# A change to a kernel

A Trainium2 kernel in Tile for eight cores. Each change is traced through the code before it is run; then its result is given, and at the end why.

## The inputs

From the reference program:

~~~python
D_MODEL = 1024
BATCH = 1
SEQ = 1024
DEPTH = 1
CTX_LEN = 256
GRID_W = 64
EPS = 1e-6
N_MOD = 6
A_WIDTH = D_MODEL
A_GROUPS = 8
A_GROUP_DIM = A_WIDTH // A_GROUPS
A_CHUNK = 128
B_HEADS = 4
B_DK = D_MODEL // 2 // B_HEADS
B_DV = D_MODEL // B_HEADS
B_QK_WIDTH = B_HEADS * B_DK
B_V_WIDTH = B_HEADS * B_DV
GATE_RANK = 16
GATE_TEMP = 16.0
GLA_CHUNK = 64
D_FF = ((8 * D_MODEL // 3 + 255) // 256) * 256
IN_SIZES = (A_WIDTH, A_WIDTH, B_QK_WIDTH, B_QK_WIDTH, B_V_WIDTH, B_V_WIDTH,
            GATE_RANK, GATE_RANK, D_MODEL, D_MODEL)
kernel_name = "hybrid_gmlp_gla_diffusion_block"
_first_inputs = setup_float32
_narrow_inputs = setup_float32
~~~

The reference program's inputs, by name, type and shape, before any split over the cores:

~~~text
x: bfloat16 [1, 1024, 1024]
c: bfloat16 [1, 1024]
ctx: bfloat16 [1, 256, 1024]
c_ctx: bfloat16 [1024]
w_ada: bfloat16 [1, 1024, 6144]
b_ada: bfloat16 [1, 6144]
norm1_g: bfloat16 [1, 1024]
w_in: bfloat16 [1, 1024, 7200]
ln_v_g: bfloat16 [1, 1024]
ln_v_b: bfloat16 [1, 1024]
w_spatial: bfloat16 [1, 8, 128, 128]
b_spatial: bfloat16 [1, 8, 128]
w_alpha_f: bfloat16 [1, 16, 512]
b_alpha_f: bfloat16 [1, 512]
w_alpha_b: bfloat16 [1, 16, 512]
b_alpha_b: bfloat16 [1, 512]
gla_norm_g: bfloat16 [1, 1024]
w_branch_a: bfloat16 [1, 1024, 1024]
w_branch_b: bfloat16 [1, 1024, 1024]
w_out: bfloat16 [1, 1024, 1024]
norm2_g: bfloat16 [1, 1024]
w_ffn_in: bfloat16 [1, 1024, 5632]
w_ffn_out: bfloat16 [1, 2816, 1024]
final_norm_g: bfloat16 [1024]
~~~

## The kernel

This version passes the check below. Parts that the changes do not touch are left out, as marked.

~~~python
from contextlib import ExitStack
from concourse import mybir
import concourse.bass as bass
BF = mybir.dt.bfloat16
F32 = mybir.dt.float32
AF = mybir.ActivationFunctionType
ALU = mybir.AluOpType
AX = mybir.AxisListType
ALL8 = ("core_a", "core_b", "hbm")
GROUPS = [list(range(8))]
EPS = 1e-6
# ... lines 12 to 18 stand in the diff
        "c": (None, ALL8),
        "c_ctx": (ALL8,),
        "w_ada": (None, ALL8, None),
        "ln_v_g": (None, ALL8),
# ... lines 23 to 32 stand in the diff
    nc = tc.nc
    pid = nc.sync.partition_id()
    with (
        tc.sbuf_pool(name="const", bufs=1) as cp,
        tc.sbuf_pool(name="rot", bufs=2) as rp,
        tc.sbuf_pool(name="shared", bufs=1) as hp,
        tc.tile_pool(name="psum", bufs=1, space=bass.MemoryType.PSUM) as pp,
# ... lines 40 to 42 left out
    ):
        wp = stack.enter_context(tc.sbuf_pool(name="phase1", bufs=1, reuse_waits="tile"))
        bp = stackb.enter_context(tc.sbuf_pool(name="phase1b", bufs=1, reuse_waits="tile"))
        def mm_ps(name="mm", dt=F32, shape=(128, 512)):
            return pp.tile(list(shape), dt, name=name, tag="mm", bufs=3)
        xt = cp.tile([128, 1024], BF, name="xt")
        ct = wp.tile([32, 1024], BF, name="ct", tag="qT")
        cc = cp.tile([128, 2], BF, name="cc")
        wada = bp.tile([128, 2048], BF, name="wada", tag="hck")
# ... lines 52 to 57 stand in the diff
        nc.sync.dma_start(out=cc[:, 0:1], in_=ins["c"][0].unsqueeze(1))
        nc.sync.dma_start(out=xt[:], in_=ins["x"][0])
        nc.scalar.dma_start(out=cc[:, 1:2], in_=ins["c_ctx"][:].unsqueeze(1))
# ... lines 61 to 66 stand in the diff
        winv = bp.tile([128, 8, 384], BF, name="winv")
        winq = bp.tile([128, 8, 640], BF, name="winq")
        wv = ins["w_in"][0].rearrange("(k p) f -> p k f", p=128)
        hd = (pid // 2) * 128
        ow = pid * 128
        nc.sync.dma_start(out=wina[:], in_=wv[:, :, 5120:5152])
        nc.sync.dma_start(out=winv[:, :, 128:256], in_=wv[:, :, bass.ds(ow + 3072, 128)])
# ... lines 74 to 82 stand in the diff
        wfi, wfo = [], []
        si = ins["w_ffn_in"][0].rearrange("(k p) (two f) -> p k two f", p=128, two=2)
        so = ins["w_ffn_out"][0].rearrange("(f p) c -> p f c", p=128)
        def load_wfi(pool, after=None):
            j = len(wfi)
            n = fsizes[j]
            t = pool.tile([128, 8, 2, n * 128], BF, name=f"wfi{j}", tag=f"wfi{j % 5}")
            if after is not None:
                nc.gpsimd.tensor_copy(t[0:1, 0, 0, 0:1], after)
            for two in range(2):
                for h in range(2):
                    nc.sync.dma_start(out=t[:, 4 * h:4 * h + 4, two, :],
                                      in_=si[:, 4 * h:4 * h + 4, two, 512 * j:512 * j + n * 128])
            wfi.append(t)
        def load_wfo():
            j = len(wfo)
            n = (8, 8, 6)[j]
            t = hp.tile([128, n, 1024], BF, name=f"wfo{j}", tag=("w_branch_a", "w_branch_b", "w_out")[j])
# ... lines 101 to 103 left out
        def gated_loads(after):
            nc.gpsimd.tensor_copy(winv[0:1, 0, 0:1], after)
            nc.sync.dma_start(out=winv[:, :, 0:128], in_=wv[:, :, bass.ds(ow + 1024, 128)])
            for at, col in ((0, hd + 2048), (256, ow + 4096), (128, ow), (384, ow + 5152), (512, ow + 6176)):
                nc.sync.dma_start(out=winq[:, :, at:at + 128], in_=wv[:, :, bass.ds(col, 128)])
            nc.sync.dma_start(out=wada2[:], in_=ins["w_ada"][0][:, 2048:6144])
            nc.sync.dma_start(out=vec[56:64, :], in_=ins["norm2_g"][0].rearrange("(a b) -> a b", b=128))
            nc.sync.dma_start(out=vec[74:75, :], in_=ins["gla_norm_g"][:, :])
# ... lines 112 to 127 stand in the diff
        msuf = cp.tile([128, 2, 128], BF, name="msuf")
        mtot = cp.tile([128, 3], BF, name="mtot")
        nhalf = cp.tile([128, 8], F32, name="nhalf")
        ssx = cp.tile([128, 2], F32, name="ssx")
        nc.vector.memset(nhalf[:], -0.5)
        nc.gpsimd.affine_select(out=ident[:], in_=ones[:], pattern=[[-1, 128]], compare_op=ALU.is_equal,
                                fill=0.0, base=0, channel_multiplier=1)
        nc.gpsimd.affine_select(out=masks[:, 0, :], in_=ones[:], pattern=[[1, 128]], compare_op=ALU.is_ge,
# ... lines 136 to 145 stand in the diff
        def rsq(out, in_, scale):
            n = in_.shape[1]
            v = cp.tile([128, 8], F32, name="rsq_v", bufs=2)
            y = cp.tile([128, 8], F32, name="rsq_y", bufs=2)
            a = cp.tile([128, 8], F32, name="rsq_a", bufs=2)
            v, y, a = v[:, 0:n], y[:, 0:n], a[:, 0:n]
            nc.vector.tensor_scalar(v, in_, scale, EPS, op0=ALU.mult, op1=ALU.add)
            nc.vector.tensor_scalar(y.bitcast(mybir.dt.int32), v.bitcast(mybir.dt.int32), -0.5, 1597463007.0,
                                    op0=ALU.mult, op1=ALU.add)
            nc.vector.tensor_scalar(v, v, -0.5, None, op0=ALU.mult)
            for it in range(3):
# ... lines 157 to 164 stand in the diff
        hlm = wp.tile([128, 1024], BF, name="hlm", tag="e3")
        hc = bp.tile([128, 8, 256], BF, name="hc")
# ... lines 167 to 179 stand in the diff
            nc.vector.scalar_tensor_tensor(scrc[:], ct[:], 1.0, ct[:], op0=ALU.mult, op1=ALU.mult,
                                           accum_out=ssx[0:32, 1:2])
            powm(rsx[:, 0:1], ssx[:, 0:1], 1.0 / 1024)
            nc.vector.tensor_scalar(thc[:], thc[:], 0.5, 0.5, op0=ALU.mult, op1=ALU.add)
# ... lines 184 to 187 left out
            psa = mm_ps()
# ... lines 189 to 191 left out
            n0 = cl.remote_dma_broadcast_einops(ada1g[:], ada1[:], remote_sem=cl.sems[0], repeat="R p f -> S p R f")
# ... lines 193 to 196 left out
            n2 = cl.remote_dma_broadcast_einops(hl[:, :, 0:512], hlm[:, 0:512], remote_sem=cl.sems[2],
                                                repeat="R p f -> S p R f")
# ... lines 199 to 203 left out
            n1 = cl.remote_dma_broadcast_einops(hc[:], hcm[:].rearrange("p k t -> p (k t)"), remote_sem=cl.sems[1],
                                                repeat="R p f -> S p R f")
            n3 = cl.remote_dma_broadcast_einops(hl[:, :, 512:1024], hlm[:, 512:1024], remote_sem=cl.sems[3],
                                                repeat="R p f -> S p R f")
            nc.vector.tensor_scalar(msuf[:], masks[:], -1.0, 1.0, op0=ALU.mult, op1=ALU.add)
            nc.vector.tensor_copy(mcum[:], masks[:])
            nc.vector.tensor_scalar(mcum[0:64, 0, :], masks[0:64, 0, :], 1.0, None, op0=ALU.subtract)
            nc.vector.tensor_scalar(mcum[64:128, 1, :], masks[64:128, 1, :], 1.0, None, op0=ALU.subtract)
            nc.vector.memset(mtot[:], 1.0)
            nc.vector.memset(mtot[64:128, 0:1], 0.0)
            nc.vector.memset(mtot[0:64, 2:3], 0.0)
            psv = pp.tile([128, 128], BF, name="psv", tag="mm", bufs=3)
# ... lines 216 to 266 stand in the diff
        qT = wp.tile([128, 1024], BF, name="qT", tag="qT")
        def zbank(b0):
            ps = pp.tile([128, 512], F32, name="z", tag="kk", bufs=2)
            for i in range(2):
                nc.tensor.matmul(ps[:, i * 256:(i + 1) * 256], afab[:, (b0 + i) * 128:(b0 + i + 1) * 128], walpha[:],
                                 start=True, stop=True)
            nc.scalar.activation(la[:, b0:b0 + 2, :, :].rearrange("p a b c -> p (a b c)"), ps[:], AF.Softplus, scale=-1.0)
        ps = mm_ps()
        for k in range(8):
            nc.tensor.matmul(ps[0:32, 0:256], wina[:, k, :], hck[:, k, :], start=(k == 0), stop=(k == 7))
        nc.vector.tensor_copy(afab[0:32, 0:256], ps[0:32, 0:256])
        ps = mm_ps()
        for b in range(2):
            for k in range(8):
# ... lines 281 to 294 stand in the diff
                for k in range(8):
                    nc.tensor.matmul(ps[:, r2 * 256:(r2 + 1) * 256], hl4[:, 2 * p + r2, k, :], winv[:, k, 0:256],
                                     start=(k == 0), stop=(k == 7))
# ... lines 298 to 304 stand in the diff
                nc.tensor.matmul(tot[:, d, b, :], la[:, b, d, :], mtot[:, d:d + 2], start=True, stop=True)
        ee = cp.tile([128, 2, N_BLK, 2], F32, name="ee")
        nc.scalar.activation(ee[:], tot[:], AF.Exp, scale=-1.0 / 16)
        kst = [wp.tile([128, N_BLK, 128], BF, name=f"kst{d}") for d in range(2)]
        kk = wp.tile([128, 8, 128], BF, name="kkt", tag="kkt")
        def k_state(b0, bn):
            for d in range(2):
                ps = mm_ps()
                o = ps[:, 0:bn * 128].rearrange("p (b c) -> p b c", b=bn)
                nc.tensor.matmul(o, msuf[:, d, :], la[:, b0:b0 + bn, d, :], start=True, stop=True)
                nc.scalar.activation(kst[d][:, b0:b0 + bn, :], o, AF.Exp, scale=-1.0 / 16)
# ... lines 316 to 329 stand in the diff
        order = [list(range(10)), [1, 0] + list(range(9, 1, -1))]
        def gla_step(s):
            ps = pp.tile([128, 2, 128], F32, name="kk", tag="kk", bufs=2)
            if s < 9:
                for d in range(2):
                    b = order[d][s]
                    nc.tensor.matmul(ps[:, d, :], kst[d][:, b, :], vnat(b), start=True, stop=True)
            for d in range(2):
                b = order[d][s]
                if s >= 2:
                    mid = ee[:, d, b, d:d + 1]
                    nc.scalar.activation(sall[d][:, b - 2, :], tprev[d][:], AF.Copy, scale=mid)
                if s == 9:
                    continue
                t = rp.tile([128, 128], F32, name=f"T{d}", bufs=3)
                if s == 0:
                    nc.vector.tensor_copy(t[:], ps[:, d, :])
                else:
                    nc.vector.scalar_tensor_tensor(t[:], tprev[d][:], ee[:, d, b, 1 - d:2 - d], ps[:, d, :],
                                                   op0=ALU.mult, op1=ALU.add)
                tprev[d] = t
        qdec = [wp.tile([128, 1024], BF, name=f"qdec{d}", tag=f"e{d}") for d in range(2)]
        kinv = [wp.tile([128, 1024], BF, name=f"kinv{d}", tag=f"e{2 + d}") for d in range(2)]
        def decays(g):
            sl = slice(g * 512, (g + 1) * 512)
            for d in range(2):
                ps = mm_ps()
                for b in range(4):
                    nc.tensor.matmul(ps[:, b * 128:(b + 1) * 128], la[:, 2 + 4 * g + b, d, :], mcum[:, d, :],
                                     start=True, stop=True)
                nc.scalar.activation(qdec[d][:, sl], ps[:], AF.Exp, scale=-1.0 / 16)
                nc.scalar.activation(kinv[d][:, sl], ps[:], AF.Exp, scale=1.0 / 16)
                nc.vector.tensor_tensor(kinv[d][:, sl], kinv[d][:, sl], kT[:, sl], ALU.mult)
        def proj_q(n):
            sl = slice(n * 512, (n + 1) * 512)
# ... lines 365 to 371 stand in the diff
        ada2g = cp.tile([128, 8, 32], F32, name="ada2g")
        wspT = cp.tile([128, 128], BF, name="wspT")
        A2A = "R P S F -> S P R F"
        def gla_att(d, g):
            ps = mm_ps()
            p3 = ps[:].rearrange("p (a b) -> p a b", a=4)
            h0, h1 = (slice(0, 64), slice(64, 128)) if d == 0 else (slice(64, 128), slice(0, 64))
            for b in range(4):
# ... lines 380 to 382 left out
                nc.tensor.matmul(p3[h0, b, h0], kb[:, h0], qb[:, h0], start=True, stop=True)
                nc.tensor.matmul(p3[:, b, h1], kb, qb[:, h1], start=True, stop=True)
            gl = slice(4 * g, 4 * g + 4)
            for hp_, hf in ((h0, h0), (slice(0, 128), h1)):
                nc.vector.tensor_tensor(attm[d][hp_, gl, hf], p3[hp_, :, hf],
# ... lines 388 to 411 stand in the diff
        uT, sr, th = late[:, 0, :], late[:, 1, :], late[:, 2, :]
        vln = late[:, 3, :].rearrange("p (r c) -> p r c", r=8)
        osq = th
        a2g = [wp.tile([128, 8, 128], BF, name=f"a2g{i}", tag=("kT", "la")[i]) for i in range(2)]
        a2a = wp.tile([128, 8, 128], BF, name="a2a", tag="qT")
        braw = wp.tile([128, 1024], BF, name="braw", tag="kkt")
        def proj_r(n):
            ps = proj(winq[:, :, 256:384], 128, n)
            sl = slice(n * 512, (n + 1) * 512)
            nc.scalar.activation(th[:, sl], ps, AF.Tanh, scale=0.5)
            nc.vector.scalar_tensor_tensor(sr[:, sl], th[:, sl], 1.0, ps, op0=ALU.add, op1=ALU.mult)
        def proj_u(n):
            nc.scalar.activation(uT[:, n * 512:(n + 1) * 512], proj(winq[:, :, 128:256], 128, n), AF.Gelu)
        def proj_g(gi, n):
            ps = proj(winq[:, :, 384 + gi * 128:512 + gi * 128], 128, n)
            tg = rp.tile([128, 512], BF, name="tg")
            nc.scalar.activation(tg[:], ps, AF.Tanh, scale=0.5)
            nc.vector.tensor_scalar(a2g[gi][:, 4 * n:4 * n + 4, :], tg[:].rearrange("p (r t) -> p r t", r=4),
                                    0.5, 0.5, op0=ALU.mult, op1=ALU.add)
        def gla_o(g):
# ... lines 432 to 446 left out
            nc.vector.scalar_tensor_tensor(braw[:, sl], po[:], vecT[:, 74:75], sr[:, sl], op0=ALU.mult, op1=ALU.mult)
        pst = pp.tile([128, 8, 128], BF, name="pst2", tag="tp", bufs=1)
        nc.tensor.transpose(pst[:, 0, :], vec[:], ident[:])
        nc.tensor.transpose(pst[:, 1, :], wsp[:], ident[:])
        nc.vector.tensor_copy(vecT[:, 56:76], pst[:, 0, 56:76])
        nc.vector.tensor_copy(wspT[:], pst[:, 1, :])
        nc.vector.tensor_scalar(vecT[:, 74:75], vecT[:, 74:75], 0.5, None, op0=ALU.mult)
        mv = cp.tile([128, 8, 2], F32, name="mv")
        rsv = cp.tile([128, 8], F32, name="rsv")
        proj_r(0)
# ... lines 457 to 476 stand in the diff
        ssd = cp.tile([128, 8, 1], F32, name="ssd")
        sso = cp.tile([128, 8], F32, name="sso")
        bT = hp.tile([128, 8, 128], BF, name="bT")
        am2 = cp.tile([128, 32], F32, name="am2")
# ... lines 481 to 487 stand in the diff
            return dg
        def gate_row(i, h, dg):
# ... lines 490 to 546 stand in the diff
        wp = p2
        yT = wp.tile([128, 8, 128], BF, name="yT")
        ty = wp.tile([128, 8, 128], BF, name="ty", tag="m1")
        def branch(w, src, gate, out, g):
            ps = mm_ps()
            for m in range(4):
                mc = slice((4 * g + m) * 128, (4 * g + m + 1) * 128)
                for k in range(8):
                    nc.tensor.matmul(ps[:, m * 128:(m + 1) * 128], w[:, k, mc], src[:, k, :],
# ... lines 556 to 576 stand in the diff
        def residual(out, ps, sl, gate, res, name):
            t = p2.tile([128, 512], F32, name="tres", bufs=2)
            w = sl.stop - sl.start
            nc.vector.tensor_tensor(t[:, 0:w], ps, gate[:, sl], ALU.mult)
            nc.vector.tensor_tensor(out[:, sl], t[:, 0:w], res[:, sl], ALU.add)
        for i, (c0, c1) in enumerate(((0, 512), (512, 768), (768, 1024))):
            sl = slice(c0, c1)
            po = pp.tile([128, 512], F32, name="po2", tag="o", bufs=2)
            for k in range(8):
# ... lines 586 to 591 stand in the diff
        xn2 = wp.tile([128, 1024], BF, name="xn2", tag="m1")
        nc.vector.tensor_scalar(xn2[:, 0:512], x1[:, 0:512], r2[:, 0:1], None, op0=ALU.mult)
        nc.scalar.activation(xn2[:, 512:1024], x1[:, 512:1024], AF.Copy, scale=r2[:, 0:1])
        h2 = wp.tile([128, 8, 128], BF, name="h2", tag="m0")
        pst = [pp.tile([128, 4, 128], BF, name=f"psh{i}", tag="mm", bufs=3) for i in range(2)]
        for k in range(8):
            nc.tensor.transpose(pst[k // 4][:, k % 4, :], xn2[:, k * 128:(k + 1) * 128], ident[:])
        for k in range(8):
            ps = pst[k // 4][:, k % 4, :]
            if k < 4:
                nc.vector.tensor_scalar(h2[:, k, :], ps, gs2[:, k:k + 1], am2[:, 8 + k:9 + k], op0=ALU.mult, op1=ALU.add)
            else:
                nc.scalar.activation(h2[:, k, :], ps, AF.Identity, scale=gs2[:, k:k + 1], bias=am2[:, 8 + k:9 + k])
        mid = wp.tile([128, 22, 128], BF, name="mid")
        for j in range(6):
            n = fsizes[j]
            pg = mm_ps()
            pa = pp.tile([128, 512], F32, name="pa", tag="o", bufs=2)
            for two, dst in ((1, pg), (0, pa)):
                for f in range(n):
                    for k in range(8):
# ... lines 613 to 620 stand in the diff
                load_wfo()
                nc.sync.dma_start(out=fgb[:], in_=ins["final_norm_g"][:].partition_broadcast(128))
            sg = p2.tile([128, 512], BF, name="sg", bufs=2)
            nc.scalar.activation(sg[:, 0:n * 128], pg[:, 0:n * 128], AF.Silu)
            nc.vector.tensor_tensor(mid[:, 4 * j:4 * j + n, :].rearrange("p a b -> p (a b)"), pa[:, 0:n * 128],
                                    sg[:, 0:n * 128], ALU.mult)
# ... lines 627 to 637 stand in the diff
                po = pp.tile([128, 512], F32, name="acc", tag="kk", bufs=2)
                for f in range(22):
                    nc.tensor.matmul(po[:, 0:c1 - c0], mid[:, f, :], wfo[f // 8][:, f % 8, sl],
                                     start=(f == 0), stop=(f == 21))
                residual(x2, po[:, 0:c1 - c0], sl, gb[1], x1, "b")
                nc.scalar.activation(scr2[:, 0:c1 - c0], x2[:, sl], AF.Square, accum_out=ss3[:, i:i + 1])
# ... lines 644 to 655 stand in the diff
                nc.scalar.activation(pall[:, r, :], pall[:, r, :], AF.Copy, scale=r3g[:, r, 0:1])
            else:
                nc.vector.tensor_scalar(pall[:, r, :], pall[:, r, :], r3g[:, r, 0:1], None, op0=ALU.mult)
            nc.sync.dma_start(out=ov[:, r, :], in_=pall[:, r, :])
~~~

## The check

Each version is built for the chip and then run in the instruction-level simulator with its race detector on. The run must end, and the outputs must be finite and agree with the reference within bounds. A version can fail by a data race, a semaphore race, a deadlock, NaN or inf, wrong values, a read of memory that it has not written, or a refusal by the build. The simulator fills memory that was never written with NaN and refuses most reads of bytes that still belong to an earlier tile. Tile gives a tile its slot at its first write; tiles of one tag take their slots in the order in which the code first writes them, while other ready work may be reordered; a deadlock over slots is found when the kernel is built.

## Change 1, to the kernel above

~~~diff
--- before.py
+++ after.py
@@ -12,7 +12,6 @@
 N_LAT = 8
 N_BLK = 10
 def input_shard_spec():
-    heads = ("core_a", "core_b")
     return {
         "x": (None, ALL8, None),
         "ctx": (None, ALL8, None),
@@ -23,10 +22,6 @@
         "ln_v_b": (None, ALL8),
         "w_spatial": (None, ALL8, None, None),
         "b_spatial": (None, ALL8, None),
-        "w_alpha_f": (None, None, heads),
-        "w_alpha_b": (None, None, heads),
-        "b_alpha_f": (None, heads),
-        "b_alpha_b": (None, heads),
         "gla_norm_g": (None, ALL8),
     }
 def kernel(tc, ins, outs):
@@ -52,6 +47,7 @@
         wada2 = wp.tile([128, 4096], BF, name="wada2", tag="t8")
         vec = cp.tile([128, 128], BF, name="vec")
         walpha = cp.tile([33, 256], BF, name="walpha")
+        walls = cp.tile([33, 4, 2, 128], BF, name="walls")
         ones = cp.tile([128, 128], BF, name="ones")
         warm = cp.tile([128, 1], BF, name="warm")
         nc.vector.memset(ones[:], 1.0)
@@ -61,6 +57,7 @@
         nc.scalar.dma_start(out=ct[:], in_=ins["ctx"][0])
         nc.sync.dma_start(out=wada[:], in_=ins["w_ada"][0][:, 0:2048])
         nc.scalar.activation(warm[:], ones[:, 0:1], AF.Tanh)
+        nc.vector.memset(walls[:], 0.0)
         nc.vector.memset(walpha[:], 0.0)
         nc.vector.memset(vec[:], 0.0)
         wina = bp.tile([128, 8, 32], BF, name="wina")
@@ -74,9 +71,12 @@
         nc.sync.dma_start(out=winv[:, :, 256:384], in_=wv[:, :, bass.ds(hd + 2560, 128)])
         nc.sync.dma_start(out=vec[0:8, :], in_=ins["norm1_g"][0].rearrange("(a b) -> a b", b=128))
         nc.sync.dma_start(out=vec[8:56, :], in_=ins["b_ada"][0].rearrange("(a b) -> a b", b=128))
+        for d, (w, b) in enumerate((("w_alpha_f", "b_alpha_f"), ("w_alpha_b", "b_alpha_b"))):
+            nc.sync.dma_start(out=walpha[16 * d:16 * d + 16, 128 * d:128 * d + 128], in_=ins[w][0][:, bass.ds(hd, 128)])
+            nc.sync.dma_start(out=walpha[32:33, 128 * d:128 * d + 128], in_=ins[b][:, bass.ds(hd, 128)])
         lngb = cp.tile([128, 2, 128], BF, name="lngb")
         wsp = cp.tile([128, 128], BF, name="wsp")
-        bsp = cp.tile([1, 4, 128], BF, name="bsp")
+        bsp = cp.tile([1, 128], BF, name="bsp")
         wbig = {}
         fgb = cp.tile([128, 1024], BF, name="fgb")
         fsizes = [4, 4, 4, 4, 4, 2]
@@ -112,16 +112,17 @@
             nc.sync.dma_start(out=lngb[:, 0, :], in_=ins["ln_v_g"][0].partition_broadcast(128))
             nc.sync.dma_start(out=lngb[:, 1, :], in_=ins["ln_v_b"][0].partition_broadcast(128))
             nc.sync.dma_start(out=wsp[:], in_=ins["w_spatial"][0, 0])
-            for i in range(4):
-                nc.sync.dma_start(out=bsp[:, i, :], in_=ins["b_spatial"][0])
-            for nm in ("w_branch_a", "w_branch_b", "w_out"):
+            nc.sync.dma_start(out=bsp[:], in_=ins["b_spatial"][0])
+            load_big("w_branch_a")
+            load_big("w_branch_b")
+        def load_big(nm, after=None):
                 t = hp.tile([128, 8, 1024], BF, name=nm, tag=nm)
                 src = ins[nm][0].rearrange("(k p) f -> p k f", p=128)
+                if after is not None:
+                    nc.gpsimd.tensor_copy(t[0:1, 0, 0:1], after)
                 for h in range(4):
                     nc.sync.dma_start(out=t[:, 2 * h:2 * h + 2, :], in_=src[:, 2 * h:2 * h + 2, :])
                 wbig[nm] = t
-            load_wfi(hp)
-            load_wfi(hp)
         ident = cp.tile([128, 128], BF, name="ident")
         masks = cp.tile([128, 2, 128], BF, name="masks")
         mcum = cp.tile([128, 2, 128], BF, name="mcum")
@@ -136,10 +137,9 @@
                                 fill=0.0, base=0, channel_multiplier=-1)
         nc.gpsimd.affine_select(out=masks[:, 1, :], in_=ones[:], pattern=[[-1, 128]], compare_op=ALU.is_ge,
                                 fill=0.0, base=0, channel_multiplier=1)
-        nc.gpsimd.dma_start(out=walpha[0:16, 0:128], in_=ins["w_alpha_f"][0])
-        nc.gpsimd.dma_start(out=walpha[16:32, 128:256], in_=ins["w_alpha_b"][0])
-        nc.gpsimd.dma_start(out=walpha[32:33, 0:128], in_=ins["b_alpha_f"][:, :])
-        nc.gpsimd.dma_start(out=walpha[32:33, 128:256], in_=ins["b_alpha_b"][:, :])
+        for d, (w, b) in enumerate((("w_alpha_f", "b_alpha_f"), ("w_alpha_b", "b_alpha_b"))):
+            nc.gpsimd.dma_start(out=walls[16 * d:16 * d + 16, :, d, :], in_=ins[w][0].rearrange("p (h c) -> p h c", h=4))
+            nc.gpsimd.dma_start(out=walls[32:33, :, d, :], in_=ins[b].rearrange("p (h c) -> p h c", h=4))
         def powm(out, in_, scale):
             nc.vector.tensor_scalar(out, in_, scale, EPS, op0=ALU.mult, op1=ALU.add)
             nc.gpsimd.tensor_tensor(out, out, nhalf[0:out.shape[0], 0:out.shape[1]], ALU.pow)
@@ -157,8 +157,7 @@
                 nc.vector.tensor_tensor(a, y, y, ALU.mult)
                 nc.vector.tensor_tensor(a, a, v, ALU.mult)
                 nc.vector.scalar_tensor_tensor(out if it == 2 else y, a, 1.5, y, op0=ALU.add, op1=ALU.mult)
-        afab = wp.tile([33, 1280], BF, name="afab", tag="afab")
-        attm = [wp.tile([128, 8, 128], BF, name=f"attm{d}") for d in range(2)]
+        afab = wp.tile([33, 384], BF, name="afab")
         ada1 = cp.tile([128, 32], F32, name="ada1")
         ada1g = cp.tile([128, 8, 32], F32, name="ada1g")
         hcm = cp.tile([128, 8, 32], BF, name="hcm")
@@ -167,13 +166,16 @@
         hl = bp.tile([128, 8, 1024], BF, name="hl")
         vecT = cp.tile([128, 128], F32, name="vecT")
         scr = wp.tile([128, 1024], BF, name="scr", tag="e0")
-        scrc = wp.tile([32, 1024], BF, name="scrc", tag="la")
+        scrc = wp.tile([32, 1024], BF, name="scrc", tag="kkt")
         xn = wp.tile([128, 1024], BF, name="xn", tag="e1")
         cn = wp.tile([32, 1024], BF, name="cn", tag="e2")
         rsx = cp.tile([128, 2], F32, name="rsx")
         sil = cp.tile([128, 2], BF, name="sil")
         thc = cp.tile([128, 2], F32, name="thc")
-        with tc.collective(replica_groups=GROUPS, shared_outs=[ada1g[:], hc[:], hl[:]], sems=4) as cl:
+        la = wp.tile([128, N_BLK, 2, 128], BF, name="la", tag="la")
+        lao = wp.tile([128, 4, 2, 256], BF, name="lao", tag="attm")
+        hom = wp.tile([128, 8, 128], BF, name="hom", tag="e1")
+        with tc.collective(replica_groups=GROUPS, shared_outs=[ada1g[:], hc[:], hl[:], la[:, 2:10]], sems=5) as cl:
             nc.vector.memset(afab[32:33, :], 1.0)
             nc.scalar.activation(scr[:], xt[:], AF.Square, accum_out=ssx[:, 0:1])
             nc.scalar.activation(thc[:], cc[:], AF.Tanh, scale=0.5)
@@ -216,51 +218,67 @@
             nc.tensor.transpose(psv[:, 0:64], vec[0:64, :], ident[0:64, 0:64])
             nc.vector.tensor_copy(vecT[:, 0:56], psv[:, 0:56])
             cl.wait_inc(cl.sems[0], n0, acquire=[ada1g[:]])
+            am = cp.tile([128, 16, 2], F32, name="am")
+            nc.vector.tensor_reduce(am[:].rearrange("p a b -> p (a b)"), ada1g[:].rearrange("p r f -> p f r"),
+                                    AX.X, ALU.add)
+            gs1 = cp.tile([128, 2, 8], F32, name="gs1")
+            sh1 = cp.tile([128, 2, 8], F32, name="sh1")
+            for v in range(2):
+                nc.vector.scalar_tensor_tensor(gs1[:, v, :], am[:, 8:16, v], 1.0, vecT[:, 16:24], op0=ALU.add, op1=ALU.add)
+                nc.vector.tensor_tensor(sh1[:, v, :], am[:, 0:8, v], vecT[:, 8:16], ALU.add)
+            for v in range(2):
+                nc.vector.tensor_tensor(gs1[:, v, :], gs1[:, v, :], vecT[:, 0:8], ALU.mult)
+            hl4 = hl[:].rearrange("p r (k t) -> p r k t", k=8)
+            gated_loads(gs1[0:1, 0, 0:1])
+            def shift_scale(eng, o, src, v, k):
+                if eng == 0:
+                    nc.vector.tensor_scalar(o, src, gs1[:, v, k:k + 1], sh1[:, v, k:k + 1], op0=ALU.mult, op1=ALU.add)
+                elif eng == 1:
+                    nc.scalar.activation(o, src, AF.Identity, scale=gs1[:, v, k:k + 1], bias=sh1[:, v, k:k + 1])
+                else:
+                    nc.gpsimd.tensor_scalar(o, src, gs1[:, v, k:k + 1], sh1[:, v, k:k + 1], op0=ALU.mult, op1=ALU.add)
+            def modulate(n, ks):
+                for k in ks:
+                    o = hl4[:, 4 * n:4 * n + 4, k, :]
+                    shift_scale((0, 0, 1, 2)[k % 4], o, o, 0, k)
+            for k in range(8):
+                shift_scale((0, 0, 1, 0, 0, 1, 0, 2)[k], hom[:, k, :], hlm[:, k * 128:(k + 1) * 128], 0, k)
+            ps = mm_ps()
+            for k in range(8):
+                nc.tensor.matmul(ps[0:32, 0:128], wina[:, k, :], hom[:, k, :], start=(k == 0), stop=(k == 7))
+            nc.vector.tensor_copy(afab[0:32, 256:384], ps[0:32, 0:128])
+            for hh in range(2):
+                ps = mm_ps()
+                nc.tensor.matmul(ps[:], afab[:, 256:384],
+                                 walls[:, 2 * hh:2 * hh + 2, :, :].rearrange("p a b c -> p (a b c)"), start=True, stop=True)
+                p3 = ps[:].rearrange("p (h c) -> p h c", h=2)
+                nc.scalar.activation(lao[:, 2 * hh:2 * hh + 2, 0, :], p3, AF.Softplus, scale=-1.0)
+                nc.vector.tensor_copy(lao[:, 2 * hh:2 * hh + 2, 1, :], lao[:, 2 * hh:2 * hh + 2, 0, :])
+            n4 = cl.remote_dma_broadcast_einops(la[:, 2:10].rearrange("p r d c -> p r (d c)"),
+                                                lao[:].rearrange("p h j c -> p (h j) c"), remote_sem=cl.sems[4],
+                                                rearrange="R P S F -> S P R F")
             cl.wait_inc(cl.sems[2], n2, acquire=[hl[:, :, 0:512]])
             cl.wait_inc(cl.sems[1], n1, acquire=[hc[:]])
             cl.wait_inc(cl.sems[3], n3, acquire=[hl[:, :, 512:1024]])
-        am = cp.tile([128, 16, 2], F32, name="am")
-        nc.vector.tensor_reduce(am[:].rearrange("p a b -> p (a b)"), ada1g[:].rearrange("p r f -> p f r"), AX.X, ALU.add)
-        gs1 = cp.tile([128, 2, 8], F32, name="gs1")
-        sh1 = cp.tile([128, 2, 8], F32, name="sh1")
-        for v in range(2):
-            nc.vector.tensor_tensor(sh1[:, v, :], am[:, 0:8, v], vecT[:, 8:16], ALU.add)
-            nc.vector.scalar_tensor_tensor(gs1[:, v, :], am[:, 8:16, v], 1.0, vecT[:, 16:24], op0=ALU.add, op1=ALU.add)
-            nc.vector.tensor_tensor(gs1[:, v, :], gs1[:, v, :], vecT[:, 0:8], ALU.mult)
-        hl4 = hl[:].rearrange("p r (k t) -> p r k t", k=8)
-        gated_loads(gs1[0:1, 0, 0:1])
-        def modulate(n, ks):
-            for k in ks:
-                o = hl4[:, 4 * n:4 * n + 4, k, :]
-                if k % 4 == 2:
-                    nc.scalar.activation(o, o, AF.Identity, scale=gs1[:, 0, k:k + 1], bias=sh1[:, 0, k:k + 1])
-                elif k % 4 == 3:
-                    nc.gpsimd.tensor_scalar(o, o, gs1[:, 0, k:k + 1], sh1[:, 0, k:k + 1], op0=ALU.mult, op1=ALU.add)
-                else:
-                    nc.vector.tensor_scalar(o, o, gs1[:, 0, k:k + 1], sh1[:, 0, k:k + 1], op0=ALU.mult, op1=ALU.add)
+            cl.wait_inc(cl.sems[4], n4, acquire=[la[:, 2:10]])
         modulate(0, range(4))
         modulate(1, range(4))
         hck = bp.tile([128, 8, 256], BF, name="hck", tag="hck")
         hcv = hc[:].rearrange("p r (k t) -> p k r t", k=8)
         for k in range(8):
-            o = hck[:, k, :].rearrange("p (r t) -> p r t", r=8)
-            if k in (2, 4, 6):
-                nc.scalar.activation(o, hcv[:, k], AF.Identity, scale=gs1[:, 1, k:k + 1], bias=sh1[:, 1, k:k + 1])
-            elif k == 7:
-                nc.gpsimd.tensor_scalar(o, hcv[:, k], gs1[:, 1, k:k + 1], sh1[:, 1, k:k + 1], op0=ALU.mult, op1=ALU.add)
-            else:
-                nc.vector.tensor_scalar(o, hcv[:, k], gs1[:, 1, k:k + 1], sh1[:, 1, k:k + 1], op0=ALU.mult, op1=ALU.add)
+            shift_scale((0, 0, 1, 0, 1, 0, 1, 2)[k], hck[:, k, :].rearrange("p (r t) -> p r t", r=8), hcv[:, k], 1, k)
         modulate(0, range(4, 8))
         modulate(1, range(4, 8))
+        attm2 = wp.tile([128, 2, 8, 128], BF, name="attm", tag="attm")
+        attm = [attm2[:, d] for d in range(2)]
         for d in range(2):
-            nc.gpsimd.memset(attm[d][:], 0.0)
+            nc.gpsimd.memset(attm[d], 0.0)
         def proj(w, m, n):
             ps = mm_ps()
             o3 = ps[0:m, :].rearrange("p (r t) -> p r t", r=4)
             for k in range(8):
                 nc.tensor.matmul(o3, w[:, k, :], hl4[:, 4 * n:4 * n + 4, k, :], start=(k == 0), stop=(k == 7))
             return ps[0:m, :]
-        la = wp.tile([128, N_BLK, 2, 128], BF, name="la", tag="la")
         vk = wp.tile([128, 2, 256], BF, name="vk")
         vt = wp.tile([128, 8, 256], BF, name="vt")
         kT = wp.tile([128, 1024], BF, name="kT", tag="kT")
@@ -281,14 +299,9 @@
                 nc.tensor.matmul(ps[:, b * 256:(b + 1) * 256], hck[:, k, b * 128:(b + 1) * 128], winv[:, k, 128:384],
                                  start=(k == 0), stop=(k == 7))
         nc.vector.tensor_copy(vk[:].rearrange("p a b -> p (a b)"), ps[:])
-        for n in range(2):
-            nc.vector.tensor_copy(afab[0:32, 256 + n * 512:768 + n * 512], proj(wina, 32, n))
-            if n == 0:
-                zbank(0)
-            ps = proj(winv[:, :, 256:384], 128, n)
-            nc.vector.tensor_copy(kT[:, n * 512:(n + 1) * 512], ps)
-            for i in range(2):
-                zbank(2 + 4 * n + 2 * i)
+        zbank(0)
+        def proj_k(n):
+            nc.vector.tensor_copy(kT[:, n * 512:(n + 1) * 512], proj(winv[:, :, 256:384], 128, n))
         def proj_v(p):
             ps = mm_ps()
             for r2 in range(2):
@@ -298,7 +311,8 @@
             nc.vector.tensor_copy(vt[:, 2 * p:2 * p + 2, :].rearrange("p a b -> p (a b)"), ps[:])
         def vnat(b):
             return vk[:, b, 0:128] if b < 2 else vt[:, b - 2, 128:256]
-        proj_v(0)
+        proj_k(0)
+        proj_k(1)
         tot = pp.tile([128, 2, N_BLK, 2], F32, name="tot", tag="tp", bufs=1)
         for d in range(2):
             for b in range(N_BLK):
@@ -316,14 +330,15 @@
                 src = vk[:, :, 128:256] if b0 == 0 else kk[:, b0 - 2:b0 - 2 + bn, :]
                 nc.vector.tensor_tensor(kst[d][:, b0:b0 + bn, :], kst[d][:, b0:b0 + bn, :], src, ALU.mult)
         k_state(0, 2)
-        proj_v(1)
+        proj_v(0)
         ps = pp.tile([128, 8, 128], BF, name="pst", tag="tp", bufs=1)
         for b in range(8):
             nc.tensor.transpose(ps[:, b, :], kT[:, b * 128:(b + 1) * 128], ident[:])
         nc.vector.tensor_copy(kk[:], ps[:])
         k_state(2, 4)
+        proj_v(1)
+        k_state(6, 4)
         proj_v(2)
-        k_state(6, 4)
         sall2 = bp.tile([128, 2, 8, 128], BF, name="sall", tag="hck")
         sall = [sall2[:, d] for d in range(2)]
         tprev = [None, None]
@@ -365,7 +380,7 @@
             nc.vector.tensor_scalar(qT[:, sl], proj(winq[:, :, 0:128], 128, n), 128.0 ** -0.5, None, op0=ALU.mult)
             for d in range(2):
                 nc.vector.tensor_tensor(qdec[d][:, sl], qdec[d][:, sl], qT[:, sl], ALU.mult)
-        gv = wp.tile([128, 8, 128], BF, name="gv", tag="afab")
+        gv = wp.tile([128, 8, 128], BF, name="gv")
         bst = cp.tile([128, 8, 6], F32, name="bst")
         bstg = cp.tile([128, 8, 48], F32, name="bstg")
         ada2 = cp.tile([128, 32], F32, name="ada2")
@@ -388,24 +403,27 @@
                                         masks[hp_, d:d + 1, hf].to_broadcast([hp_.stop - hp_.start, 4, 64]), ALU.mult)
         with tc.collective(replica_groups=GROUPS, shared_outs=[bstg[:], ada2g[:]], sems=2) as cl:
             gla_step(0)
-            decays(0)
             proj_v(3)
             gla_step(1)
+            decays(0)
+            proj_q(0)
             decays(1)
-            proj_q(0)
             gla_step(2)
             nc.scalar.activation(gv[:], vt[:, :, 0:128], AF.Gelu)
+            proj_q(1)
+            gla_step(3)
             psa = mm_ps()
             for m in range(32):
                 nc.tensor.matmul(psa[:, m:m + 1], wada2[:, m * 128:(m + 1) * 128], sil[:, 0:1], start=True, stop=True)
             nc.vector.tensor_copy(ada2[:], psa[:, 0:32])
-            n2 = cl.remote_dma_broadcast_einops(ada2g[:], ada2[:], remote_sem=cl.sems[1], repeat="R p f -> S p R f")
-            proj_q(1)
-            gla_step(3)
             for r in range(8):
                 nc.vector.bn_stats(bst[:, r, :], gv[:, r, :])
+            n2 = cl.remote_dma_broadcast_einops(ada2g[:], ada2[:], remote_sem=cl.sems[1], repeat="R p f -> S p R f")
             n = cl.remote_dma_broadcast_einops(bstg[:], bst[:].rearrange("p a b -> p (a b)"), remote_sem=cl.sems[0],
                                                repeat="R p f -> S p R f")
+            load_big("w_out", after=bst[0:1, 7, 0:1])
+            load_wfi(hp)
+            load_wfi(hp)
             cl.wait_inc(cl.sems[1], n2, acquire=[ada2g[:]])
             cl.wait_inc(cl.sems[0], n, acquire=[bstg[:]])
         late = wp.tile([128, 4, 1024], BF, name="late", tag="t8")
@@ -457,20 +475,23 @@
         gla_step(4)
         proj_r(1)
         gla_step(5)
+        proj_u(0)
+        gla_step(6)
         gla_att(0, 0)
         gla_att(1, 0)
-        gla_step(6)
-        proj_u(0)
+        proj_u(1)
+        gla_step(7)
         b4 = bstg[:].rearrange("p r (b s) -> p r b s", s=6)
         for r in range(8):
             nc.vector.bn_aggr(mv[:, r, :], b4[:, :, r, :])
-        gla_step(7)
+        rsq(rsv[:], mv[:, :, 1], 1.0)
         gla_att(0, 1)
         gla_att(1, 1)
         gla_step(8)
+        for r in range(8):
+            nc.vector.tensor_scalar(vln[:, r, :], gv[:, r, :], mv[:, r, 0:1], rsv[:, r:r + 1],
+                                    op0=ALU.subtract, op1=ALU.mult)
         gla_step(9)
-        rsq(rsv[:], mv[:, :, 1], 1.0)
-        proj_u(1)
         ad = hp.tile([128, 8, 128], BF, name="ad")
         bd = hp.tile([128, 8, 128], BF, name="bd")
         gd = [hp.tile([128, 8, 128], BF, name=f"gd{i}") for i in range(2)]
@@ -481,7 +502,7 @@
         gs2 = cp.tile([128, 8], F32, name="gs2")
         gb = [cp.tile([128, 1024], BF, name=f"gb{i}") for i in range(2)]
         def dgs(i, h):
-            dg = rp.tile([128, 4, 128], BF, name="dg")
+            dg = rp.tile([128, 4, 128], BF, name="dg", bufs=3)
             for m in range(4):
                 c = 24 * i + 4 * h + m
                 nc.vector.tensor_scalar(dg[:, m, :], ident[:], am2[:, c:c + 1], None, op0=ALU.mult)
@@ -490,57 +511,50 @@
             ps = mm_ps()
             nc.tensor.matmul(ps[:], ones[:], dg[:].rearrange("p a b -> p (a b)"), start=True, stop=True)
             nc.scalar.activation(gb[i][:, h * 512:(h + 1) * 512], ps[:], AF.Copy)
-        with tc.collective(replica_groups=GROUPS, shared_outs=[bd[:], ssd[:]], sems=2) as cl:
+        with tc.collective(replica_groups=GROUPS, shared_outs=[bd[:], ssd[:], ad[:], gd[0][:], gd[1][:]], sems=5) as cl:
+            proj_g(0, 0)
+            nc.vector.tensor_tensor(vln, vln, lngb[:, 0:1, :].to_broadcast([128, 8, 128]), ALU.mult)
+            nc.vector.tensor_tensor(vln, vln, lngb[:, 1:2, :].to_broadcast([128, 8, 128]), ALU.add)
             gla_o(0)
-            for r in range(8):
-                nc.vector.tensor_scalar(vln[:, r, :], gv[:, r, :], mv[:, r, 0:1], rsv[:, r:r + 1],
-                                        op0=ALU.subtract, op1=ALU.mult)
             gla_o(1)
-            proj_g(0, 0)
+            proj_g(0, 1)
             ps = mm_ps()
             for s in range(8):
                 nc.tensor.matmul(ps[:, s:s + 1], osq[:, s * 128:(s + 1) * 128], ones[:, 0:1], start=True, stop=True)
             nc.vector.tensor_copy(sso[:], ps[:, 0:8])
-            n = cl.remote_dma_broadcast_einops(ssd[:], sso[:].unsqueeze(2), remote_sem=cl.sems[0], rearrange=A2A)
-            n2 = cl.remote_dma_broadcast_einops(bd[:], braw[:].rearrange("p (s t) -> p s t", s=8),
+            ns = cl.remote_dma_broadcast_einops(ssd[:], sso[:].unsqueeze(2), remote_sem=cl.sems[0], rearrange=A2A)
+            nb = cl.remote_dma_broadcast_einops(bd[:], braw[:].rearrange("p (s t) -> p s t", s=8),
                                                 remote_sem=cl.sems[1], rearrange=A2A)
-            cl.wait_inc(cl.sems[0], n, acquire=[ssd[:]])
-            cl.wait_inc(cl.sems[1], n2, acquire=[bd[:]])
-        with tc.collective(replica_groups=GROUPS, shared_outs=[ad[:], gd[0][:], gd[1][:]], sems=3) as cl:
-            nc.vector.tensor_tensor(vln, vln, lngb[:, 0:1, :].to_broadcast([128, 8, 128]), ALU.mult)
-            nc.vector.tensor_tensor(vln, vln, lngb[:, 1:2, :].to_broadcast([128, 8, 128]), ALU.add)
-            proj_g(0, 1)
             for g in range(2):
                 ps = mm_ps()
-                nc.tensor.matmul(ps[:], ones[0:1, :], bsp[:].rearrange("p a b -> p (a b)"), start=True, stop=False,
+                nc.tensor.matmul(ps[:].rearrange("p (a b) -> p a b", a=4), ones[0:1, :],
+                                 bsp[:].unsqueeze(1).to_broadcast([1, 4, 128]), start=True, stop=False,
                                  skip_group_check=True)
                 for b in range(4):
                     nc.tensor.matmul(ps[:, b * 128:(b + 1) * 128], vln[:, 4 * g + b, :], wspT[:],
                                      start=False, stop=(b == 3), skip_group_check=True)
                 nc.vector.tensor_tensor(a2a[:, 4 * g:4 * g + 4, :], ps[:].rearrange("p (r t) -> p r t", r=4),
                                         uT[:, g * 512:(g + 1) * 512].rearrange("p (r t) -> p r t", r=4), ALU.mult)
-            na = cl.remote_dma_broadcast_einops(ad[:], a2a[:], remote_sem=cl.sems[0], rearrange=A2A)
-            ng0 = cl.remote_dma_broadcast_einops(gd[0][:], a2g[0][:], remote_sem=cl.sems[1], rearrange=A2A)
+            na = cl.remote_dma_broadcast_einops(ad[:], a2a[:], remote_sem=cl.sems[2], rearrange=A2A)
+            ng0 = cl.remote_dma_broadcast_einops(gd[0][:], a2g[0][:], remote_sem=cl.sems[3], rearrange=A2A)
+            proj_g(1, 0)
             nc.vector.tensor_reduce(am2[:], ada2g[:].rearrange("p r f -> p f r"), AX.X, ALU.add)
             nc.vector.tensor_tensor(am2[:], am2[:], vecT[:, 24:56], ALU.add)
             nc.vector.scalar_tensor_tensor(gs2[:], am2[:, 16:24], 1.0, vecT[:, 56:64], op0=ALU.add, op1=ALU.mult)
-            d0 = dgs(0, 0)
-            d1 = dgs(0, 1)
-            proj_g(1, 0)
-            gate_row(0, 0, d0)
-            gate_row(0, 1, d1)
             proj_g(1, 1)
-            ng1 = cl.remote_dma_broadcast_einops(gd[1][:], a2g[1][:], remote_sem=cl.sems[2], rearrange=A2A)
-            rso = cp.tile([128, 4], F32, name="rso")
-            s3 = ssd[:].rearrange("p (h two) o -> p h (two o)", two=2)
-            nc.vector.tensor_tensor(rso[:].unsqueeze(2), s3[:, :, 0:1], s3[:, :, 1:2], ALU.add)
-            rsq(rso[:], rso[:], 1.0 / 256)
-            diag = rp.tile([128, 4, 128], BF, name="dg")
-            for h in range(4):
-                nc.vector.tensor_scalar(diag[:, h, :], ident[:], rso[:, h:h + 1], None, op0=ALU.mult)
-            cl.wait_inc(cl.sems[0], na, acquire=[ad[:]])
-            cl.wait_inc(cl.sems[1], ng0, acquire=[gd[0][:]])
-            cl.wait_inc(cl.sems[2], ng1, acquire=[gd[1][:]])
+            ng1 = cl.remote_dma_broadcast_einops(gd[1][:], a2g[1][:], remote_sem=cl.sems[4], rearrange=A2A)
+            cl.wait_inc(cl.sems[0], ns, acquire=[ssd[:]])
+            cl.wait_inc(cl.sems[1], nb, acquire=[bd[:]])
+            cl.wait_inc(cl.sems[2], na, acquire=[ad[:]])
+            cl.wait_inc(cl.sems[3], ng0, acquire=[gd[0][:]])
+            cl.wait_inc(cl.sems[4], ng1, acquire=[gd[1][:]])
+        rso = cp.tile([128, 4], F32, name="rso")
+        s3 = ssd[:].rearrange("p (h two) o -> p h (two o)", two=2)
+        nc.vector.tensor_tensor(rso[:].unsqueeze(2), s3[:, :, 0:1], s3[:, :, 1:2], ALU.add)
+        rsq(rso[:], rso[:], 1.0 / 256)
+        diag = rp.tile([128, 4, 128], BF, name="dg", bufs=3)
+        for h in range(4):
+            nc.vector.tensor_scalar(diag[:, h, :], ident[:], rso[:, h:h + 1], None, op0=ALU.mult)
         stackb.close()
         stack.close()
         p2 = stack.enter_context(tc.sbuf_pool(name="phase2", bufs=1, reuse_waits="tile"))
@@ -556,21 +570,24 @@
                                      start=(k == 0), stop=(k == 7))
             gl = slice(4 * g, 4 * g + 4)
             nc.vector.tensor_tensor(out[:, gl, :], ps[:].rearrange("p (m t) -> p m t", m=4), gate[:, gl, :], ALU.mult)
-        load_wfi(p2, after=gd[1][0:1, 0, 0:1])
+        load_wfi(p2, after=am2[0:1, 0:1])
         load_wfi(p2)
         load_wfi(p2)
-        branch(wbig["w_branch_a"], ad, gd[0], yT, 0)
+        for g in range(2):
+            branch(wbig["w_branch_a"], ad, gd[0], yT, g)
         psr = mm_ps()
         nc.tensor.matmul(psr[:], ones[:], diag[:].rearrange("p a b -> p (a b)"), start=True, stop=True)
         nc.vector.tensor_tensor(bT[:].rearrange("p (h two) t -> p h two t", two=2),
                                 bd[:].rearrange("p (h two) t -> p h two t", two=2),
                                 psr[:].rearrange("p (h t) -> p h t", h=4).unsqueeze(2).to_broadcast([128, 4, 2, 128]),
                                 ALU.mult)
-        branch(wbig["w_branch_a"], ad, gd[0], yT, 1)
+        for h in range(2):
+            gate_row(0, h, dgs(0, h))
         for g in range(2):
             branch(wbig["w_branch_b"], bT, gd[1], ty, g)
             gl = slice(4 * g, 4 * g + 4)
             nc.vector.tensor_tensor(yT[:, gl, :], yT[:, gl, :], ty[:, gl, :], ALU.add)
+        dg2 = [dgs(1, h) for h in range(2)]
         x1 = wp.tile([128, 1024], F32, name="x1")
         scr2 = wp.tile([128, 512], BF, name="scr2")
         ss2 = cp.tile([128, 4], F32, name="ss2")
@@ -586,6 +603,8 @@
                 nc.tensor.matmul(po[:, 0:c1 - c0], yT[:, k, :], wbig["w_out"][:, k, sl], start=(k == 0), stop=(k == 7))
             residual(x1, po[:, 0:c1 - c0], sl, gb[0], xt, "a")
             nc.scalar.activation(scr2[:, 0:c1 - c0], x1[:, sl], AF.Square, accum_out=ss2[:, i:i + 1])
+        for h in range(2):
+            gate_row(1, h, dg2[h])
         r2 = cp.tile([128, 1], F32, name="r2")
         nc.vector.tensor_reduce(r2[:], ss2[:, 0:3], AX.X, ALU.add)
         powm(r2[:], r2[:], 1.0 / 1024)
@@ -613,8 +632,6 @@
                         nc.tensor.matmul(dst[:, f * 128:(f + 1) * 128], wfi[j][:, k, two, f * 128:(f + 1) * 128],
                                          h2[:, k, :], start=(k == 0), stop=(k == 7))
             if j == 0:
-                for h in range(2):
-                    gate_row(1, h, dgs(1, h))
                 load_wfi(hp)
                 load_wfo()
                 load_wfo()
@@ -627,11 +644,11 @@
         x2 = x1
         xo = wp.tile([128, 1024], BF, name="xo")
         ss3 = cp.tile([128, 4], F32, name="ss3")
-        parts = ((0, 512), (512, 896), (896, 1024))
+        parts = ((0, 384), (384, 640), (640, 896), (896, 1024))
         pall = p2.tile([128, 8, 1024], BF, name="pall", tag="wfi2")
         r3 = cp.tile([128, 1], F32, name="r3")
         r3g = cp.tile([128, 8, 1], F32, name="r3g")
-        with tc.collective(replica_groups=GROUPS, shared_outs=[pall[:], r3g[:]], sems=4) as cl:
+        with tc.collective(replica_groups=GROUPS, shared_outs=[pall[:], r3g[:]], sems=5) as cl:
             ns = []
             for i, (c0, c1) in enumerate(parts):
                 sl = slice(c0, c1)
@@ -644,12 +661,12 @@
                 nc.vector.tensor_tensor(xo[:, sl], x2[:, sl], fgb[:, sl], ALU.mult)
                 ns.append(cl.remote_dma_broadcast_einops(pall[:, :, sl], xo[:, sl], remote_sem=cl.sems[i],
                                                          repeat="R p f -> S p R f"))
-            nc.vector.tensor_reduce(r3[:], ss3[:, 0:3], AX.X, ALU.add)
+            nc.vector.tensor_reduce(r3[:], ss3[:, 0:4], AX.X, ALU.add)
             powm(r3[:], r3[:], 1.0 / 1024)
-            n = cl.remote_dma_broadcast_einops(r3g[:], r3[:], remote_sem=cl.sems[3], repeat="R p f -> S p R f")
+            n = cl.remote_dma_broadcast_einops(r3g[:], r3[:], remote_sem=cl.sems[4], repeat="R p f -> S p R f")
             for i, (c0, c1) in enumerate(parts):
                 cl.wait_inc(cl.sems[i], ns[i], acquire=[pall[:, :, c0:c1]])
-            cl.wait_inc(cl.sems[3], n, acquire=[r3g[:]])
+            cl.wait_inc(cl.sems[4], n, acquire=[r3g[:]])
         ov = outs[0][0].rearrange("(r p) f -> p r f", p=128)
         for r in range(8):
             if r in (2, 5):
~~~

### Trace

1. Inventory, in diff order.
 - Spec: the `heads` sharding goes, so each core gets the whole alpha weights and biases.
 - `walls` [33,4,2,128] is added, zeroed and filled by gpsimd DMAs. `walpha` is now sliced at `hd` on sync. `bsp` shrinks to [1,128].
 - `load_big` is split out. The `w_out` load and the two `load_wfi(hp)` calls move to the second collective.
 - `afab` becomes [33,384]. `scrc` takes tag `kkt`, `la` is the first tenant of its tag, `lao` takes `attm` and `hom` takes `e1`.
 - First collective: `la[:, 2:10]` is shared, sems=5, and modulation values, `hom`, `lao` and an all-to-all `n4` are added.
 - `proj_k` replaces the alpha loop; `k_state`, `proj_v`, `decays` and `proj_q` are reordered. `gv` gets its own tag.
 - Late phase: steps are reordered, two collectives merge into one with five semaphores, and `dg` has bufs=3.
 - Phase 2: gate rows move; the output has four parts and five semaphores.

2. Do the alpha operands have the right shapes? `B_QK_WIDTH` is 512, so `ins[w][0]` is [16,512]. `hd=(pid//2)*128` gives 0,0,128,…,384, so `bass.ds(hd, 128)` stays inside. `hd` is set before the loop, from `nc.sync.partition_id()`, and the DMAs are on sync. `walls[16*d:16*d+16, :, d, :]` is [16,4,128], matching `"p (h c) -> p h c", h=4`; the bias is [1,4,128]. The off-direction halves keep the zero from `nc.vector.memset(walls[:], 0.0)`, and the DMAs to the same tile are ordered after it by tile dependencies. Legal and written.

3. Does the new head projection compute the old `la` blocks? `hom[:, k, :]` is this core's `hlm` chunk k, scaled by `gs1[:, 0, k]` and `sh1[:, 0, k]`, as `modulate` does for every rank's chunk. All eight k are written before the `wina` matmuls. `ps[0:32, 0:128]` goes to `afab[0:32, 256:384]`; row 32 is 1.0 from `memset(afab[32:33, :], 1.0)`. For hh=0 the matmul has K=33, 128 stationary columns and N=2·2·128=512 fp32, one 2 KiB bank. The Trainium skill's PSUM page limits a matmul to that, so it fits. `p3` is [128,2,256] and goes to `lao[:, 0:2, 0, :]`; vector copies it to j=1. hh=1 fills heads 2 and 3. All 2048 elements of `lao` are written before the send.

4. Does the all-to-all deliver the right head? The input is `"p h j c -> p (h j) c"`, [128,8,256], so slot S=2h+j. Core S uses head S//2=h. S=0 gives head 0; S=5 gives head 2, j=1; S=7 gives head 3. The output `la[:, 2:10]` is [128,8,256] with (d c) inner, the inner order of `walls`. Source rank R lands in block 2+R, the block formerly computed from `hl4` rank R. It agrees.

5. Can `zbank` read past the shortened `afab`? The only remaining call is `zbank(0)`: columns 0:256, written from the context `ps[0:32, 0:256]`. It writes `la[:, 0:2]`, disjoint from the remote range. `tot` reads all ten blocks after `cl.wait_inc(cl.sems[4], n4, acquire=[la[:, 2:10]])`. No unwritten byte.

6. Is there a cycle between wait and send in the first collective? `n4` needs `gs1`, hence `ada1g`, hence semaphore 0 at `n0`. Every core issues `n0` from local `ada1` before that wait, and `n2`, `n1`, `n3` are also written before it. `n4` is waited on only at the end, so all eight cores can reach it. Each of `sems[0]` to `sems[4]` has one broadcast and one wait in this collective, so no increment of another of its broadcasts can meet a wait. `gated_loads` now runs inside the block: its gpsimd copy needs `gs1`, which is already computed, and `load_big` is defined before the call.

7. Do shared slots meet in order? Tag `e1`: `xn`, `hom`, `qdec[1]`. Tag `kkt`: `scrc` (2048 B), `kk`, `braw`. Tag `attm`: `lao` then `attm2`, both 4096 B. The memset of `attm2` is after the collective and must follow the remote DMA's read of `lao`, a tile release. Tag `la`: `la` then `a2g[1]`, first written in `proj_g(1, 0)` after the last read of `la` in `decays(1)`. No earlier tile holds the `la` slot when peers write, since `scrc` moved off it. No tenant needs a successor to progress.

8. Space: growth is walls 2048 + dg 1024 + gv 2048 − afab 1792 − bsp 768 = 2560 B per partition. Printed totals, small tiles rounded to 32 B: const 20800, rot 8192, shared 92160, phase1b 41472, phase1 44800. The sum is 207424. The skill's SBUF page gives about 208 KiB usable, about 212,800, leaving about 5,400 B. Left-out lines could hold more, but nothing printed overflows. Phase 2 is smaller than the two pools it replaces.

9. Are the reordered gated-attention steps fed? `proj_k(0)` and `proj_k(1)` precede the `kT` transposes; `kk` precedes `k_state(2, 4)` and `k_state(6, 4)`. `gla_step(0)` uses blocks 0 and 1 from `vk`; step 2 uses blocks 2 and 9, and `proj_v(3)` is earlier. `decays(0)` precedes `proj_q(0)`, `decays(1)` precedes `proj_q(1)`. The Gelu into `gv` follows all four `proj_v`. `attm2` is zeroed before `gla_att`. `rsq(rsv…)` follows the `bn_aggr` loop and precedes the `vln` subtraction.

10. Merged collective: `ns`, `nb`, `na`, `ng0`, `ng1` use semaphores 0 to 4, waited with matching indices. `rso` reads `ssd` after the block, so the acquire covers it. `a2g[0]` is complete after `proj_g(0, 1)`, before `ng0`; `a2g[1]` after `proj_g(1, 1)`, before `ng1`. The broadcast moving operand `bsp` is [1,4,128] against an output of [128,4,128], with a zero step on a free dimension, partition 0 only. `start=True` covers all 512 columns, so the four following matmuls accumulate on set bits.

11. Does `dg` starve with three slots? Order of first writes: `diag`, `dgs(0,0)`, `dgs(0,1)`, then `dgs(1,0)` after the `psr` matmul frees slot 0, then `dgs(1,1)` after gate row (0,0). Those readers are written earlier and wait for nothing later. `gb[0]` is written before the first residual, `gb[1]` before the second. `load_wfi(p2, after=am2[0:1, 0:1])` is an SBUF read by gpsimd, legal; the list index still runs 0,1 then 2 to 4 then 5.

12. Output parts: widths 384, 256, 256, 128 cover 1024. `ss3` is [128,4] and all four columns are written before `ss3[:, 0:4]` is reduced. Semaphores 0 to 3 serve the parts and 4 serves `r3`; sems=5.

13. Weighing: no step gave a fault. The riskiest new access is the remote write into `la[:, 2:10]`, closed by its `shared_outs` entry and by the wait on `cl.sems[4]`. What remains is the reuse of `lao`'s bytes, the narrow space margin and unseen lines. The forecast is a pass.

Verdict before the run: it passes the check (chance of passing: 77 in 100).

### Result

The version passed the check.

## Why change 1 passed

A near version deadlocked:

~~~text
concourse.bass_interp.DeadlockException: Deadlock detected!
Core 0, ins I-1039, BassTilePoolBoundary (release boundary of pool phase1) from kernel.py::559 deadlocked waiting for instruction I-1046, InstTensorCopy from kernel.py::91 to complete in instruction I-1039
Core 0, ins I-1039, BassTilePoolBoundary (release boundary of pool phase1) from kernel.py::559 deadlocked waiting for instruction I-1976, BassTileRelease from test.py::541 to start in instruction I-1039
[cut]
~~~

From that version to this one:

~~~diff
--- before.py
+++ after.py
@@ -571,5 +571,5 @@
             gl = slice(4 * g, 4 * g + 4)
             nc.vector.tensor_tensor(out[:, gl, :], ps[:].rearrange("p (m t) -> p m t", m=4), gate[:, gl, :], ALU.mult)
-        load_wfi(p2, after=a2g[1][0:1, 0, 0:1])
+        load_wfi(p2, after=am2[0:1, 0:1])
         load_wfi(p2)
         load_wfi(p2)
~~~

The weak place is the first phase-2 load, `load_wfi(p2, after=am2[0:1, 0:1])`. `load_wfi` begins with `nc.gpsimd.tensor_copy(t[0:1, 0, 0, 0:1], after)`. It runs after `stackb.close()` and `stack.close()` and writes a `p2` tile, so its source must not belong to a closed pool whose released space that tile needs.

`am2` comes from `cp`, which is still open. The copy therefore adds no accessor to `phase1`, whose release needs nothing written after the close.

The near version passed `a2g[1][0:1, 0, 0:1]`. `a2g` is a `wp` tile of `phase1`, tag `la`. The message has I-1039, "release boundary of pool phase1", waiting for `InstTensorCopy` I-1046 and for `BassTileRelease` I-1976. I-1046 comes from kernel.py::91, which is the `tensor_copy` line of `load_wfi`, and only this call passes `after`, so it is this copy. It writes a `p2` tile, and that tile can have its space only after the boundary. The boundary waits for the copy, as the message prints, because the copy is the last reader of `a2g[1]`; I-1976 is probably that tile's release, though the message names no tile. That closes the cycle; the return edge is in the cut text, but changing the copy's source, and nothing else, removed the deadlock.

The rule, that a pool's release waits for every access of its tiles, comes from the message and the Tile model. The starting kernel passed `gd[1]`, from the `hp` pool, and was safe for the same reason. The change replaced that source. The chip was not run.

The trace in hindsight. The forecast was right, but no step closed the deciding risk. Step 11 reached the line and said only "an SBUF read by gpsimd, legal"; it never asked which pool holds `am2`. Step 13 named the write into `la[:, 2:10]` as riskiest instead.

Step 8 is false in one number: "const 20800". The printed `cp` tiles, rounded to 32 B, add up to 20768, so the sum is 207392, not 207424, and the margin still about 5,400. Its other pool totals and the growth of 2560 recount correctly.

Step 8 could not see left-out lines, and step 7's "No tenant needs a successor to progress" was asserted, not traced. The pass settles the space doubt, since the kernel was built, and it settles the reuse of `lao`'s bytes in the simulator only.

To carry over. When a load placed after a pool's close is made to wait by copying from a tile, check which pool owns that tile: one from the closed pool makes the pool's release wait for a copy that needs the released space.
